# A change to a kernel

A Trainium2 kernel in raw Bass. Each change is traced through the code before it is run; then its result is given, and at the end why.

## The inputs

From the reference program:

~~~python
D_MODEL = 1024
BATCH = 1
SEQ = 512
DEPTH = 2
CHUNK = 64
N_META = 16
SSM_GROUP = 16
SSM_GROUPS = D_MODEL // SSM_GROUP
SSM_STATE = 64
SSM_DT_MIN = 1e-3
SSM_DT_MAX = 1e-1
N_HEADS = 16
N_KV_HEADS = 4
HEAD_DIM = 64
Q_PER_KV = N_HEADS // N_KV_HEADS
WINDOW = 128
WINDOW_CHUNKS = WINDOW // CHUNK
QKV_DIM = (N_HEADS + 2 * N_KV_HEADS) * HEAD_DIM
D_FF = -(-8 * D_MODEL // (3 * 256)) * 256
RMS_EPS = 1e-5
NEG_INF = -1e30
kernel_name = "interleaved_s5_swa_sink_hybrid"
_drawn_inputs = setup_inputs
def setup_inputs(seed: int = 0) -> dict:
    key = jax.random.key(seed)
    ks = jax.random.split(key, 24)
    n_ssm = (DEPTH + 1) // 2
    n_att = DEPTH // 2
    f32 = jnp.float32
    nrm = lambda k, shape, s: jax.random.normal(k, shape, f32) * s
    n_idx = jnp.arange(SSM_STATE, dtype=f32)
    return {
        "x": nrm(ks[0], (BATCH, SEQ, D_MODEL), 1.0),
        "meta_tokens": nrm(ks[1], (N_META, D_MODEL), 1.0),
        "ln_mix": 1.0 + nrm(ks[2], (DEPTH, D_MODEL), 0.02),
        "ln_ffn": 1.0 + nrm(ks[3], (DEPTH, D_MODEL), 0.02),
        "ssm_lam_re": -0.5 + nrm(ks[4], (n_ssm, SSM_GROUPS, SSM_STATE), 0.01),
        "ssm_lam_im": math.pi * n_idx[None, None, :] + nrm(ks[5], (n_ssm, SSM_GROUPS, SSM_STATE), 0.01),
        "ssm_log_dt": jax.random.uniform(ks[6], (n_ssm, SSM_GROUPS), f32,
                                         minval=math.log(SSM_DT_MIN), maxval=math.log(SSM_DT_MAX)),
        "ssm_b_re": nrm(ks[7], (n_ssm, SSM_GROUPS, SSM_STATE, SSM_GROUP), (2 * SSM_GROUP) ** -0.5),
        "ssm_b_im": nrm(ks[8], (n_ssm, SSM_GROUPS, SSM_STATE, SSM_GROUP), (2 * SSM_GROUP) ** -0.5),
        "ssm_c_re": nrm(ks[9], (n_ssm, SSM_GROUPS, SSM_GROUP, SSM_STATE), SSM_STATE ** -0.5),
        "ssm_c_im": nrm(ks[10], (n_ssm, SSM_GROUPS, SSM_GROUP, SSM_STATE), SSM_STATE ** -0.5),
        "ssm_d": nrm(ks[11], (n_ssm, D_MODEL), 1.0),
        "ssm_w_glu_a": nrm(ks[12], (n_ssm, D_MODEL, D_MODEL), D_MODEL ** -0.5),
        "ssm_w_glu_b": nrm(ks[13], (n_ssm, D_MODEL, D_MODEL), D_MODEL ** -0.5),
        "attn_w_qkv": nrm(ks[14], (n_att, D_MODEL, QKV_DIM), D_MODEL ** -0.5),
        "attn_b_qkv": nrm(ks[15], (n_att, QKV_DIM), 0.02),
        "attn_sinks": nrm(ks[16], (n_att, N_HEADS), 0.5),
        "attn_w_o": nrm(ks[17], (n_att, N_HEADS * HEAD_DIM, D_MODEL), (N_HEADS * HEAD_DIM) ** -0.5),
        "attn_b_o": nrm(ks[18], (n_att, D_MODEL), 0.02),
        "ffn_w_gate": nrm(ks[19], (DEPTH, D_MODEL, D_FF), D_MODEL ** -0.5),
        "ffn_w_up": nrm(ks[20], (DEPTH, D_MODEL, D_FF), D_MODEL ** -0.5),
        "ffn_w_down": nrm(ks[21], (DEPTH, D_FF, D_MODEL), D_FF ** -0.5),
        "ln_f": 1.0 + nrm(ks[22], (D_MODEL,), 0.02),
    }
def setup_inputs(seed=0):
    import zlib
    import numpy as np
    out = dict(_drawn_inputs(seed))
    spreads = {}
    factors = {'ln_mix': 5.061,
     'ln_ffn': 2.93,
     'ssm_lam_re': 64.0,
     'attn_b_qkv': 2.863,
     'attn_sinks': 64.0,
     'attn_b_o': 19.821,
     'ln_f': 7.964}
    for name, (base, spread) in spreads.items():
        noise = np.random.default_rng([zlib.crc32(name.encode()), seed]).standard_normal(out[name].shape)
        drawn = base * np.exp(spread * noise) if base else spread * noise
        out[name] = __import__('jax').numpy.asarray(drawn.astype(out[name].dtype))
    for name, factor in factors.items():
        out[name] = (out[name] * factor).astype(out[name].dtype)
    return out
~~~

## The kernel

This version passes the check below. Parts that the changes do not touch are left out, as marked.

~~~python
import math
from contextlib import ExitStack
import concourse.bass as bass
from concourse import mybir
F32 = mybir.dt.float32
F32R = mybir.dt.float32r
ALU = mybir.AluOpType
ACT = mybir.ActivationFunctionType
AX_X = mybir.AxisListType.X
P = 128
D = 1024
KB = D // P
SEQ, META = 512, 16
L = SEQ + META
HALF = L // 2
EPS = 1e-5
# ... lines 17 to 34 left out
BLOCKS = SEQ // QB
BAND = 2 * CHUNK
WIN = META + BAND
WINDOWS = SEQ // CHUNK - 1
HALVES = ((0, 0), (0, 1), (1, 0), (1, 1))
ROWS = 32
STEPS = KV_HEADS * BLOCKS
GLU_EARLY = 6
# ... lines 43 to 48 stand in the diff
FF = -(-8 * D // (3 * 256)) * 256
FB = FF // P
DOWN_TILES = ((0, 6), (6, 6), (12, 5), (17, 5))
QUAD_GLU, N_GLU = 0, 4
QUAD_UP = (4, 28)
N_UP = FB // 2
QUAD_DOWN = (QUAD_UP[0] + N_UP, QUAD_UP[1] + N_UP)
N_DOWN = 4
QUAD_KV = QUAD_DOWN[0] + 2 * N_DOWN
# ... lines 58 to 62 left out
STREAM_LINE, STREAM_SHIFT = 512, 256
FIRST = 256
def trunk(nc, x, meta_tokens, ln_mix, ln_ffn, lam_re, lam_im, log_dt, b_re, b_im, c_re, c_im,
          ssm_d, w_glu_a, w_glu_b, w_qkv, b_qkv, sinks, w_o, b_o, w_gate, w_up, w_down, ln_f, out):
    ctx = ExitStack()
    with ctx:
# ... lines 69 to 73 left out
        def sem(name):
            return ctx.enter_context(nc.semaphore(name))
        residual = sb("residual", [P, KB, L])
# ... lines 77 to 85 left out
        w_high = sb("w_high", [P, 2, KB, P], F32R, align=STREAM_LINE)
# ... lines 87 to 90 left out
        w_low = sb("w_low", [P, 2, KB, P], F32R, align=STREAM_LINE)
        diag_mask = sb("diag_mask", [2 * GROUP, GROUP])
        ident = sb("ident", [P, P])
        ones = sb("ones", [P, P])
        neg_half = sb("neg_half", [P, 8])
# ... lines 96 to 99 left out
        mean_sq = sb("mean_sq", [P, 8])
        rstd = sb("rstd", [P, 8])
        banks = ctx.enter_context(nc.psum_tensor("banks", [P, 8, 512], F32))
# ... lines 103 to 119 left out
        gate = sb("gate", [P, 2, L])
        prod = sb("prod", [P, 2, L])
        square = sb("square", [P, L])
        sq_sum = sb("sq_sum", [P, L])
        rstd_row = sb("rstd_row", [P, L])
        diag = sb("diag", [P, L])
        tokens = ExitStack()
# ... lines 127 to 185 left out
        out_row = sb("out_row", [P, 4, D], scope=fin)
# ... lines 187 to 194 left out
        scaled = sb("scaled", [P, KB, L], scope=last_input)
# ... lines 196 to 202 left out
        raw_loaded = [sem("raw_loaded0"), sem("raw_loaded1")]
        rows_loaded, consts_loaded, gain_loaded = sem("rows_loaded"), sem("consts_loaded"), sem("gain_loaded")
        bc_loaded = [sem(f"bc_loaded{i}") for i in range(4)]
        x_loaded = [sem(f"x_loaded{i}") for i in range(4)]
        toep_placed, keys_swapped, out_stored = sem("toep_placed"), sem("keys_swapped"), sem("out_stored")
        w_rounded, w_split, w_used = sem("w_rounded"), sem("w_split"), sem("w_used")
        gate_ready, gate_scaled, pre_ready = sem("gate_ready"), sem("gate_scaled"), sem("pre_ready")
        up_taken, added, a_rounded, a_split = sem("up_taken"), sem("added"), sem("a_rounded"), sem("a_split")
        squared, sq_added = sem("squared"), sem("sq_added")
        mean_summed, mean_taken, rstd_ready = sem("mean_summed"), sem("mean_taken"), sem("rstd_ready")
        diag_ready, rstd_spread, rstd_copied = sem("diag_ready"), sem("rstd_spread"), sem("rstd_copied")
        x_rounded, x_split = sem("x_rounded"), sem("x_split")
        dve_step, pool_step = sem("dve_step"), sem("pool_step")
        consts_made, dt_ready, mag_ready, lam_ready = sem("consts_made"), sem("dt_ready"), sem("mag_ready"), sem("lam_ready")
        dt_arg, mag_arg, angle_ready, trig_ready, rows_ready = sem("dt_arg"), sem("mag_arg"), sem("angle_ready"), sem("trig_ready"), sem("rows_ready")
        vecs_t, vecs_ready, rows_t = sem("vecs_t"), sem("vecs_ready"), sem("rows_t")
        nat_tr, nat_copied, nat_ready, c_copied = sem("nat_tr"), sem("nat_copied"), sem("nat_ready"), sem("c_copied")
        x_squared, mean_ready0, rstd0 = sem("x_squared"), sem("mean_ready0"), sem("rstd0")
        res_t, res_copied, u_normed, u_tr, u_copied = sem("res_t"), sem("res_copied"), sem("u_normed"), sem("u_tr"), sem("u_copied")
        coarse_ready, rows_cleared, side_ready, starts_ready = sem("coarse_ready"), sem("rows_cleared"), sem("side_ready"), sem("starts_ready")
        inj_ready, inj_tr, inj_copied = sem("inj_ready"), sem("inj_tr"), sem("inj_copied")
        turn_ready, read_ready = sem("turn_ready"), sem("read_ready")
        v_ready, k_ready, k_copied, zeros_made = sem("v_ready"), sem("k_ready"), sem("k_copied"), sem("zeros_made")
        d_ready, state_ready, y_ready, gelu_ready, y_stored, bbar_placed = sem("d_ready"), sem("state_ready"), sem("y_ready"), sem("gelu_ready"), sem("y_stored"), sem("bbar_placed")
        y_placed = [sem("y_placed0"), sem("y_placed1")]
        gt_rounded, gt_split, pairs_cleared = sem("gt_rounded"), sem("gt_split"), sem("pairs_cleared")
        fine_ready, powers_ready, k_stored, zeros_stored = sem("fine_ready"), sem("powers_ready"), sem("k_stored"), sem("zeros_stored")
        kv_scaled, kv_ready, pads_cleared, v_tr, v_rows_ready = sem("kv_scaled"), sem("kv_ready"), sem("pads_cleared"), sem("v_tr"), sem("v_rows_ready")
        q_scaled, q_ready, scores_ready, shifted, prob_ready = sem("q_scaled"), sem("q_ready"), sem("scores_ready"), sem("shifted"), sem("prob_ready")
# ... lines 232 to 240 stand in the diff
            return banks[:, 2:4, 0:PB * CS]
        def parts_of(n):
            return [(0, FIRST, 512 - FIRST), (FIRST, L - FIRST, 0)] if n == L else [(META, SEQ, 0)]
        def bank_view(first, n):
            if n != L:
                return banks[:, first, 0:SEQ]
            return banks[:, first:first + 2, :].rearrange("p b c -> p (b c)")[:, 512 - FIRST:512 - FIRST + L]
        def tokens_of(ap, n):
            return ap if n == L else ap[:, META:L]
        def layer_rows(full, short, m, n):
            return rows(full, m, 0, L) if n == L else rows(short, m, 0, SEQ)
        def cols(ap, n):
            return ap.rearrange("p (h c) -> p h c", h=2) if n == L else ap[:, META:L]
        def norm_tiles(n):
            return (88, 6, 0) if n == L else (128, 4, META)
        def rows(ap, m, a=0, e=L):
            return ap[:, m, a:e] if isinstance(m, int) else ap[:, bass.ds(m, 1), a:e].rearrange("p o c -> p (o c)")
        def gain_of(name, m):
            return vecs[:, VEC[name] + m:VEC[name] + m + 1] if isinstance(m, int) else vecs[:, bass.ds(m + VEC[name], 1)]
# ... lines 260 to 271 left out
        def _(sp):
            def load_tile(quad, tile, src, rows=KB, wait=True):
                if wait:
                    sp.wait_ge(w_split, 4 * quad + 2 * tile - 2)
                sp.dma_start(raw[:, tile, 0:rows, :], src).then_inc(raw_loaded[tile], 16)
# ... lines 277 to 299 left out
            for i in range(4):
# ... lines 301 to 305 left out
                sp.dma_start(xt[META // T:C, 2 * i:2 * i + 2, :], xv[:, 2 * i:2 * i + 2, :]).then_inc(x_loaded[i], 16)
                sp.dma_start(xt[0:META // T, 2 * i:2 * i + 2, :], mv[:, 2 * i:2 * i + 2, :]).then_inc(x_loaded[i], 16)
# ... lines 308 to 357 left out
            for j in range(4):
                sp.wait_ge(out_left, j + 1)
                sp.wait_ge(out_right, j + 1)
                sp.dma_start(out[0, j * P:(j + 1) * P, :], out_row[:, j, :]).then_inc(out_stored, 16)
            sp.wait_ge(out_stored, 64)
        @block.gpsimd
        def _(pool):
# ... lines 365 to 377 left out
            nc.gpsimd.tensor_tensor(dt_row[:], two[0:PAIRS, 0:2], dt_log2[:], ALU.pow).then_inc(dt_ready, 1)
            pool.wait_ge(mag_arg, 1)
            nc.gpsimd.tensor_tensor(col["mag"][:], two[:], cols_in[:, 2], ALU.pow).then_inc(mag_ready, 1)
# ... lines 381 to 383 left out
            nc.gpsimd.tensor_tensor(rstd[0:C, 0:T], mean_sq[0:C, 0:T], neg_half[0:C, 0:T], ALU.pow).then_inc(rstd0, 1)
            def turns(b):
# ... lines 386 to 397 left out
                nc.gpsimd.tensor_tensor(grid, grid, cross.rearrange("p n a f -> p n (a f)"), ALU.add).then_inc(turn_ready, 1)
            def reads(b):
                pr = slice(b * PB, (b + 1) * PB)
# ... lines 401 to 406 left out
                l_re, l_im = (tab[:, pr].rearrange("p r i t -> p (r i) t").unsqueeze(3).to_broadcast(shape) for tab in (power_re, power_im))
                nc.gpsimd.tensor_tensor(table, c, l_re, ALU.mult)
                step(nc.gpsimd.tensor_tensor(cross, c_x, l_im, ALU.mult))
                flat_table = table.rearrange("p n t q -> p n (t q)")
                nc.gpsimd.tensor_tensor(flat_table, flat_table, cross.rearrange("p n t q -> p n (t q)"), ALU.add).then_inc(read_ready, 1)
            pool.wait_ge(c_copied, 2)
# ... lines 413 to 420 stand in the diff
            for b in range(1, BATCHES):
                reads(b)
                turns(b)
            def norm(index, n):
                tt, nt, _ = norm_tiles(n)
                pool.wait_ge(mean_taken, index + 1)
                nc.gpsimd.tensor_tensor(rstd[0:tt, 0:nt], mean_sq[0:tt, 0:nt], neg_half[0:tt, 0:nt],
                                        ALU.pow).then_inc(rstd_ready, 1)
            def feed_forward(layer, n, it0):
                a, e = (0, L) if n == L else (META, L)
                with pool.Fori(0, N_UP, 1) as i:
                    for j in range(2):
                        pool.wait_ge(gate_ready, 2 * i + (2 * it0 + j + 1))
                        nc.gpsimd.tensor_tensor(gate[:, j, a:e], gate[:, j, a:e], rstd_row[:, a:e], ALU.mult).then_inc(gate_scaled, 1)
            norm(0, L)
            feed_forward(0, L, N_GLU)
            norm(1, L)
            pool.wait_ge(w_used, 4 * QUAD_KV)
# ... lines 439 to 445 stand in the diff
                quad, off = quad + off // 4, off % 4
                slot, j = off // 2, off % 2
                act.wait_ge(raw_loaded[slot], 16 * (quad + 1))
                if wait:
                    act.wait_ge(w_used, 4 * quad + off + 1 - wait)
                nc.scalar.copy(high[:, j], raw[:, slot, :, j * P:(j + 1) * P]).then_inc(w_rounded, 1)
# ... lines 452 to 454 left out
            def squares(s):
# ... lines 456 to 458 left out
                nc.scalar.activation(banks[0:C, 6:8, :], xt[:, s, :].rearrange("c (h n) -> c h n", h=2), ACT.Square, accum_out=mean_sq[0:C, s:s + 1]).then_inc(x_squared, 1)
            res_v = residual[:].rearrange("p k (c s) -> p k c s", s=T)
# ... lines 461 to 497 left out
            act.wait_ge(nat_ready, 1)
# ... lines 499 to 515 left out
            def side(b):
# ... lines 517 to 573 left out
            for b in range(BATCHES - 1):
# ... lines 575 to 582 left out
                elif b == BATCHES - 2:
                    round_weights(QUAD_GLU, 1, wait=0)
# ... lines 585 to 589 left out
                if b == BATCHES - 4:
                    round_weights(QUAD_GLU, 0, wait=0)
                if b + 2 == BATCHES - 1:
                    lags(BATCHES - 1)
            for b in range(BATCHES - 2, BATCHES):
                gelu(b)
                store_outputs(b)
                if b == BATCHES - 1:
                    round_input(b - 1)
                    round_weights(QUAD_GLU, 2, wait=0, high=g_high)
# ... lines 600 to 602 left out
            round_weights(QUAD_GLU, 3, wait=0, high=g_high)
            round_input(BATCHES - 1)
            def updated(k, m, n, gain):
                act.wait_ge(added, k + 1)
                act.wait_ge(sq_added, k)
                a, e = (0, L) if n == L else (META, L)
                if gain != "ln_f":
                    x_m = rows(x1_high, m, 0, SEQ) if gain == "ln_ffn1" else rows(x_high, m, a, e)
                    nc.scalar.mul(x_m, rows(residual, m, a, e), gain_of(gain, m)).then_inc(x_rounded, 1)
                nc.scalar.activation(square[:, a:e], rows(residual, m, a, e), ACT.Square).then_inc(squared, 1)
            def gated(quad, it, func, n):
                for j in range(2):
                    act.wait_ge(w_used, 4 * quad + j + 1)
                    if it > 0:
                        act.wait_ge(up_taken, 2 * it - 1 + j)
                    nc.scalar.activation(tokens_of(gate[:, j], n), bank_view(2 * j, n), func).then_inc(gate_ready, 1)
                    if it > 0:
                        round_weights(quad, 2 + j)
                for j in range(2):
                    round_weights(quad, 4 + j, wait=2 if it > 0 else 4)
# ... lines 623 to 626 left out
            def spread_norm(index, n):
                act.wait_ge(rstd_spread, index + 1)
                nc.scalar.copy(cols(rstd_row[:], n), rstd_banks(n)).then_inc(rstd_copied, 1)
            def feed_forward(layer, n, it0, adds0, index, gain):
                a, e = (0, L) if n == L else (META, L)
                def up(i, first=False):
                    quad = QUAD_UP[layer] + i
                    for j in range(2):
# ... lines 635 to 637 left out
                        act.wait_ge(pre_ready, 2 * i + (2 * N_UP * layer + j + 1))
                        nc.scalar.activation(gate[:, j, a:e], gate[:, j, a:e], ACT.Silu).then_inc(gate_ready, 1)
                    for j in range(2):
                        round_weights(quad, 4 + j)
                        act.wait_ge(up_taken, 2 * i + (2 * it0 + j + 1))
                        nc.scalar.copy(layer_rows(a_high, a1_high, 2 * i + j, n), prod[:, j, a:e]).then_inc(a_rounded, 1)
                def down(i, last):
                    quad = QUAD_DOWN[layer] + 2 * i
                    for off in range(6):
                        round_weights(quad, 2 + off)
                    for j in range(2):
                        if not last:
                            round_weights(quad, 8 + j)
                        updated(2 * i + (adds0 + j), 2 * i + j, n, gain)
                up(0, first=True)
                with act.Fori(1, N_UP, 1) as i:
                    up(i)
                if layer == 0:
                    with act.Fori(0, N_DOWN, 1) as i:
                        down(i, False)
# ... lines 658 to 664 stand in the diff
                if off == 0:
                    spread_norm(1, L)
                act.wait_ge(kv_scaled, off + 1)
                dst = k_t[:, off, 0, :] if off < 2 else v_t[:, off - 2, :]
                first = VEC["b_qkv"] + HEADS * HD // P + off
                nc.scalar.activation(dst, (gate if off < 2 else prod)[:, off % 2, :], ACT.Identity,
                                     bias=vecs[:, first:first + 1]).then_inc(kv_ready, 1)
            def query_block(i):
# ... lines 673 to 676 left out
                nc.scalar.activation(q_t[:, kv % 2, j, :], gate[:, j, 0:SEQ], ACT.Identity, scale=SCALE,
                                     bias=q_bias[:, i:i + 1]).then_inc(q_ready, 1)
            def exponentials(s):
                b = s % BLOCKS
                act.wait_ge(shifted, s + 1)
                for h, c in HALVES:
                    w = META + CHUNK if b == 0 and c == 0 else WIN
# ... lines 684 to 702 left out
            for h in range(2):
                ins = nc.scalar.copy(v_meta[h * ROWS:h * ROWS + META, :], banks[h * ROWS:h * ROWS + META, 2, 0:KV_HEADS * HD])
            ins.then_inc(v_rows_ready, 1)
            round_weights(QUAD_Q, 4)
            query_block(2)
            for s in range(STEPS + 2):
# ... lines 709 to 712 left out
                if s >= 2:
                    out_high(s - 2)
                if s % 2 and s < QUERY_STEPS:
                    i = FIRST_QUERIES + s // 2
                    round_weights(QUAD_Q, 2 + i)
                    query_block(i)
            for m in range(KB):
# ... lines 720 to 729 stand in the diff
            def mark(ins):
                ins.then_inc(dve_step, 1)
                steps[0] += 1
            def step(ins):
                mark(ins)
                dve.wait_ge(dve_step, steps[0])
            def split_weights(quad, off, high=w_high, low=w_low):
                quad, off = quad + off // 4, off % 4
                slot, j = off // 2, off % 2
                dve.wait_ge(w_rounded, 4 * quad + (off + 1))
                nc.vector.tensor_tensor(low[:, j], raw[:, slot, :, j * P:(j + 1) * P], high[:, j],
                                        ALU.subtract).then_inc(w_split, 1)
            TT, TS, STT = nc.vector.tensor_tensor, nc.vector.tensor_scalar, nc.vector.scalar_tensor_tensor
            r = {k: v[:] for k, v in row.items()}
            dve.wait_ge(rows_loaded, 48)
            TS(dt_log2[:], dt_log[:], LOG2E, None, ALU.mult).then_inc(dt_arg, 1)
            step(TS(r["lam_re"], r["lam_re"], -1e-4, None, ALU.min))
# ... lines 747 to 759 left out
            TS(r["turns"], r["angle"], 1.0 / (2 * math.pi), ROUND, ALU.mult, ALU.add).then_inc(mag_arg, 1)
# ... lines 761 to 767 left out
            TS(r["abs_angle"], r["abs_angle"], -1.0, math.pi / 2, ALU.mult, ALU.add).then_inc(angle_ready, 1)
# ... lines 769 to 837 left out
            TS(mean_sq[0:C, 0:T], mean_sq[0:C, 0:T], 1.0 / D, EPS, ALU.mult, ALU.add).then_inc(mean_ready0, 1)
# ... lines 839 to 851 left out
            TS(power_im[:, :, 1], by_pair[:, 1], -1.0, None, ALU.mult).then_inc(powers_ready, 1)
# ... lines 853 to 867 left out
            TT(nat["b_im"][:], nat["b_im"][:], nat_t, ALU.add).then_inc(nat_ready, 1)
            dve.wait_ge(nat_ready, 1)
# ... lines 870 to 899 left out
            for b in range(BATCHES):
# ... lines 901 to 919 left out
                TT(out[:, 1], v[:, 1], cross[:, 0], ALU.add).then_inc(state_ready, 1)
# ... lines 921 to 936 left out
            def updated(k, m, n, gain):
                a, e = (0, L) if n == L else (META, L)
                if gain != "ln_f":
                    dve.wait_ge(x_rounded, k + 1)
                    high, low = (x1_high, x1_low) if gain == "ln_ffn1" else (x_high, x_low)
# ... lines 942 to 944 left out
                else:
                    dve.wait_ge(added, k + 1)
                    TS(rows(scaled, m, a, e), rows(residual, m, a, e), gain_of(gain, m), None, ALU.mult).then_inc(scaled_ready, 1)
                dve.wait_ge(squared, k + 1)
                TT(sq_sum[:, a:e], sq_sum[:, a:e], square[:, a:e], ALU.add).then_inc(sq_added, 1)
            for i in range(N_GLU):
                quad = QUAD_GLU + i
                for j in range(2):
                    split_weights(quad, (2 if i > 0 else 4) + j)
                for j in range(2):
                    dve.wait_ge(w_used, 4 * quad + 2 + j + 1)
                    dve.wait_ge(gate_ready, 2 * i + j + 1)
                    TT(prod[:, j], bank_view(4 + 2 * j, L), gate[:, j], ALU.mult).then_inc(up_taken, 1)
                    dve.wait_ge(up_taken, 2 * i + j + 1)
                    res = residual[:, 2 * i + j].rearrange("p (c s) -> p s c", s=T)
                    TT(res, res, prod[:, j].rearrange("p (s c) -> p s c", s=T), ALU.add).then_inc(added, 1)
                    if i > 0:
                        split_weights(quad, 4 + j)
                for j in range(2):
                    updated(2 * i + j, 2 * i + j, L, "ln_ffn0")
# ... lines 965 to 978 stand in the diff
                    quad = QUAD_UP[layer] + i
                    for j in range(2):
                        if first and j == 0:
                            split_weights(quad, 2)
                            dve.wait_ge(rstd_copied, index + 1)
                        dve.wait_ge(w_used, 4 * quad + (j + 1))
                        TT(tokens_of(gate[:, j], n), bank_view(2 * j, n), tokens_of(rstd_row[:], n), ALU.mult).then_inc(pre_ready, 1)
                        if not (first and j == 0):
                            split_weights(quad, 2 + j)
                    for j in range(2):
                        dve.wait_ge(w_used, 4 * quad + (2 + j + 1))
                        dve.wait_ge(gate_scaled, 2 * i + (2 * N_UP * layer + j + 1))
                        TT(tokens_of(prod[:, j], n), bank_view(4 + 2 * j, n), tokens_of(gate[:, j], n), ALU.mult).then_inc(up_taken, 1)
                        split_weights(quad, 4 + j)
                        dve.wait_ge(a_rounded, 2 * i + (2 * N_UP * layer + j + 1))
                        TT(layer_rows(a_low, a1_low, 2 * i + j, n), prod[:, j, a:e], layer_rows(a_high, a1_high, 2 * i + j, n),
                           ALU.subtract).then_inc(a_split, 1)
                def down(i, last):
                    quad = QUAD_DOWN[layer] + 2 * i
                    for off in range(6):
                        split_weights(quad, 2 + off)
                    for j in range(2):
                        dve.wait_ge(w_used, 4 * quad + (6 + j + 1))
                        r_m = rows(residual, 2 * i + j)
                        TT(tokens_of(r_m, n), tokens_of(r_m, n), bank_view(2 * j, n), ALU.add).then_inc(added, 1)
                        if not last:
                            split_weights(quad, 8 + j)
                        updated(2 * i + (adds0 + j), 2 * i + j, n, gain)
                up(0, first=True)
                with dve.Fori(1, N_UP, 1) as i:
                    up(i)
                if layer == 0:
                    with dve.Fori(0, N_DOWN, 1) as i:
                        down(i, False)
# ... lines 1013 to 1019 stand in the diff
            for j in range(2):
                TS(neg_sink[j * HD:(j + 1) * HD], sink_row[j * HD:(j + 1) * HD].rearrange("p (k j h) -> p k j h", k=KV_HEADS, j=2)[:, :, j, :],
                   -1.0, None, ALU.mult)
            for off in range(4):
                split_weights(QUAD_KV, 2 + off)
                if off == 0:
                    dve.wait_ge(rstd_copied, 2)
                dve.wait_ge(w_used, 4 * QUAD_KV + off + 1)
                TT((gate if off < 2 else prod)[:, off % 2], bank_view(2 * off, L), rstd_row[:], ALU.mult).then_inc(kv_scaled, 1)
            def query_block(i):
                dve.wait_ge(w_used, 4 * QUAD_Q + i + 1)
# ... lines 1031 to 1034 left out
                TT(gate[:, i % 2, 0:SEQ], banks[:, i % 2, :], rstd_row[:, META:], ALU.mult).then_inc(q_scaled, 1)
# ... lines 1036 to 1047 left out
            def normalize(s):
# ... lines 1049 to 1060 left out
                TT(prob_m[:, i, :, 0:META].rearrange("p (h c) k -> p h c k", h=2), prob_e[:, :, :, 0:META],
                   denom[:, i].unsqueeze(3).to_broadcast([P, 2, 2, META]), ALU.mult).then_inc(prob_scaled, 1)
# ... lines 1063 to 1066 left out
            for i in range(FIRST_QUERIES):
                split_weights(QUAD_Q, 2 + i)
                query_block(i)
            dve.wait_ge(pads_cleared, 1)
            for s in range(STEPS + 2):
# ... lines 1072 to 1076 left out
                if s % 2 and s < QUERY_STEPS:
                    i = FIRST_QUERIES + s // 2
                    query_block(i)
                    split_weights(QUAD_Q, 2 + i)
            for m in range(KB):
                dve.wait_ge(w_used, 4 * QUAD_WO + m + 1)
                STT(residual[:, m, META:], banks[:, m % 4, 0:SEQ], vecs[:, VEC["b_o"] + m:VEC["b_o"] + m + 1],
                    residual[:, m, META:], ALU.add, ALU.add).then_inc(added, 1)
                split_weights(QUAD_WO, 2 + m)
# ... lines 1086 to 1103 stand in the diff
                    for w, xx in ((high, xh), (high, xl), (low, xh)):
                        for h, (c0, cn, b0) in enumerate(parts):
                            last_one = k == w_k + nk - 1 and w is low
                            base = -META if xx.shape[2] == SEQ else 0
                            ins = nc.tensor.matmul(banks[:, bank + h, b0:b0 + cn], w[:, j, k, :],
                                                   xx[:, first_k + k, c0 + base:c0 + base + cn],
                                                   start=start and k == 0 and w is high and xx is xh,
# ... lines 1111 to 1116 stand in the diff
                ins = nc.tensor.transpose(banks[:, 5, i * PAIRS:(i + 1) * PAIRS], row[k][:], ident[0:PAIRS, 0:PAIRS])
            ins.then_inc(rows_t, 1)
            def natural(i, k):
                pe.wait_ge(bc_loaded[i], 16 if i < 2 else 32)
                if i == 1:
                    pe.wait_ge(mag_arg, 1)
                if i >= 2:
                    pe.wait_ge(nat_copied, i - 1)
                for q in range(GROUP):
# ... lines 1126 to 1129 left out
                    ins = nc.tensor.transpose(banks[:, 4 + i % 2, q * PAIRS:(q + 1) * PAIRS], src, ident[0:PAIRS, 0:PAIRS])
# ... lines 1131 to 1162 left out
            nc.tensor.transpose(banks[:, 4, 0:VECS], vecs_row[:], ident[0:VECS, 0:VECS]).then_inc(vecs_t, 1)
# ... lines 1164 to 1235 left out
            def early_glu(off, k0, k1):
                product(QUAD_GLU, off, 0, k1 - k0, glu_high, glu_low, 2 * off, L, start=k0 == 0, stop=False, used=False,
                        w_k=k0, each=lambda k: pe.wait_ge(gt_split, k + 1))
# ... lines 1239 to 1278 left out
            def last_features(k):
                pe.wait_ge(gt_split, k + 1)
                for off in range(2):
                    product(QUAD_GLU, off, 0, 1, glu_high, glu_low, 2 * off, L, start=False, stop=k == KB - 1,
                            w_k=k, used=k == KB - 1)
            last_features(KB - 2)
            pe.wait_ge(k_copied, BATCHES)
            product(QUAD_GLU, 2, 0, GLU_AHEAD, glu_high, glu_low, 4, L, stop=False, used=False, high=g_high, low=g_low)
            last_features(KB - 1)
            product(QUAD_GLU, 2, 0, KB - GLU_AHEAD, glu_high, glu_low, 4, L, start=False, w_k=GLU_AHEAD, high=g_high, low=g_low)
            pe.wait_ge(gelu_ready, BATCHES)
            product(QUAD_GLU, 3, 0, KB, glu_high, glu_low, 6, L, high=g_high, low=g_low)
            for i in range(1, N_GLU):
                for off in range(4):
                    pe.wait_ge(gate_ready if off < 2 else up_taken, 2 * i + (off % 2 - 1))
                    product(QUAD_GLU + i, off, 0, KB, glu_high, glu_low, 2 * off, L)
            def mean(index, n):
# ... lines 1296 to 1302 stand in the diff
                tt, nt, _ = norm_tiles(n)
                pe.wait_ge(diag_ready, index + 1)
                for t in range(nt):
# ... lines 1306 to 1311 stand in the diff
                        pe.wait_ge(*bank_free[off])
                    if off == 3:
                        pe.wait_ge(rstd_copied, index + 1)
                    if off >= 2 and up_free is not None:
                        pe.wait_ge(up_taken, up_free + off - 2)
                    product(quad, off, 0, KB, *x, 2 * off, n,
                            each=(lambda k: pe.wait_ge(x_split, KB * index + k + 1)) if off == 0 else None)
                    if off == 0:
                        mean(index, n)
                    if off == 1:
                        spread(index, n)
            def feed_forward(layer, n, it0, adds0, index, bank_free):
                x = (x_high, x_low) if n == L else (x1_high, x1_low)
                acts = (a_high, a_low) if n == L else (a1_high, a1_low)
                first_quad(QUAD_UP[layer], index, n, bank_free, 2 * it0 - 1 if layer == 0 else None, x)
                with pe.Fori(1, N_UP, 1) as i:
                    for off in range(4):
                        if off < 2:
                            pe.wait_ge(pre_ready, 2 * i + (2 * N_UP * layer + off - 1))
# ... lines 1331 to 1339 stand in the diff
                        if off == 2:
                            pe.wait_ge(a_split, 2 * N_UP * (layer + 1))
# ... lines 1342 to 1349 stand in the diff
                if half != 1:
                    if i < 2:
                        pe.wait_ge(kv_scaled, 1)
                    else:
                        pe.wait_ge(q_scaled, i - 1)
                n = KB if half is None else KB // 2
                product(QUAD_Q, i, 0, n, x_high, x_low, i % 2, SEQ, start=half != 1, stop=half != 0,
                        w_k=KB // 2 if half == 1 else 0, used=half != 0)
            def scores(s):
# ... lines 1359 to 1363 left out
                for h, c in HALVES:
                    hs = slice(h * HD, (h + 1) * HD)
# ... lines 1366 to 1420 left out
            for s in range(STEPS + 2):
# ... lines 1422 to 1429 left out
                if s in WO_STEPS:
                    m, k0 = WO_STEPS[s]
                    if k0 == 0:
                        pe.wait_ge(q_scaled, KB - 1 + m)
                    pe.wait_ge(o_split, (k0 // 2 + 1) * BLOCKS)
                    product(QUAD_WO, m, 0, 2, o_high, o_low, m, SEQ, start=k0 == 0, stop=False, w_k=k0, used=False)
            pe.wait_ge(o_split, STEPS)
            for m in range(KB):
                if m >= 4:
                    pe.wait_ge(added, 2 * KB + m - 3)
                if m < 2:
                    product(QUAD_WO, m, 0, KB - WO_EARLY, o_high, o_low, m, SEQ, start=False, w_k=WO_EARLY)
# ... lines 1442 to 1458 stand in the diff
def kernel(**inputs):
    import numpy as _np
    import concourse.bacc as _bacc
    from concourse import mybir as _mybir
    from concourse.bass_utils import run_bass_kernel_spmd as _run
    nc = _bacc.Bacc("TRN2", target_bir_lowering=False, num_devices=1)
# ... lines 1465 to 1469 left out
    args.append(nc.dram_tensor("out", (1, SEQ, D), F32, kind="ExternalOutput").ap())
# ... lines 1471 to 1473 left out
~~~

## The check

Each version is built for the chip and then run in the instruction-level simulator with its race detector on. The run must end, and the outputs must be finite and agree with the reference within bounds. A version can fail by a data race, a semaphore race, a deadlock, NaN or inf, wrong values, a read of memory that it has not written, or a refusal by the build. The simulator fills memory that was never written with NaN and refuses most reads of bytes that still belong to an earlier tile. The race detector takes semaphore waits and drains, with what follows from them, as order. Queue order serves between TensorE's matmuls and transposes, except in the row-tile case below; on another engine it does not order a compute instruction's write after an earlier compute instruction's read, whatever the distance. It also counts as data races, when nothing orders them, two engines on one PSUM bank and 32-partition quadrant, reads included; two matmuls from different row tiles of one tiling mode into one bank and quadrant; and two Pool instructions in which different Q7 cores both read or both write the same 16 partitions, the cores being counted from each operand's start partition. A wait on an engine's compute instruction covers its earlier compute instructions. Most reads of SBUF or PSUM bytes last written under another tensor's name are refused, padding included.

## Change 1, to the kernel above

~~~diff
--- before.py
+++ after.py
@@ -43,6 +43,7 @@
 GLU_AHEAD = 3
 FIRST_QUERIES = 3
 QUERY_STEPS = 2 * (KB - FIRST_QUERIES)
+OUT_BANKS = ((4, 6), (5, 7), (3, 2), (0, 1))
 WO_STEPS = {QUERY_STEPS + i: (i % 2, 2 * (i // 2)) for i in range(STEPS - QUERY_STEPS)}
 WO_EARLY = 2 * (len(WO_STEPS) // 2)
 SCALE = 1.0 / math.sqrt(HD)
@@ -232,9 +233,13 @@
         prob_scaled, prob_tr, prob_t_ready = sem("prob_scaled"), sem("prob_tr"), sem("prob_t_ready")
         o_ready, o_rounded, o_split = sem("o_ready"), sem("o_rounded"), sem("o_split")
         scaled_ready, out_tr, out_left, out_right = sem("scaled_ready"), sem("out_tr"), sem("out_left"), sem("out_right")
+        half_summed = sem("half_summed")
         block = ctx.enter_context(nc.Block())
         def power_view():
             return banks[:, 5, :].rearrange("p (r i t) -> p r i t", i=2, t=T)
+        def half_columns(h):
+            c0 = h * SEQ // 2
+            return slice(META + c0, META + c0 + SEQ // 2), slice(c0, c0 + SEQ // 2)
         def u_bank(i):
             return 2 * (i % 2) if i < 4 else 6
         def state_banks():
@@ -413,8 +418,8 @@
             nc.gpsimd.tensor_copy(c_cross[:, :, 0], c_pair[:, :, 1])
             step(nc.gpsimd.tensor_copy(c_cross[:, :, 1], c_pair[:, :, 0]))
             pool.wait_ge(powers_ready, 1)
+            pool.wait_ge(nat_ready, 1)
             reads(0)
-            pool.wait_ge(nat_ready, 1)
             pool.wait_ge(fine_ready, 1)
             pool.wait_ge(coarse_ready, 1)
             turns(0)
@@ -439,7 +444,10 @@
             nc.gpsimd.memset(prob_m[:], 0.0).then_inc(pads_cleared, 1)
             norm(2, SEQ)
             feed_forward(1, SEQ, N_GLU + N_UP)
-            norm(3, SEQ)
+            for h in range(2):
+                pool.wait_ge(mean_taken, 3 + h + 1)
+                nc.gpsimd.tensor_tensor(rstd[:, 2 * h:2 * h + 2], mean_sq[:, 2 * h:2 * h + 2], neg_half[:, 2 * h:2 * h + 2],
+                                        ALU.pow).then_inc(rstd_ready, 1)
         @block.scalar
         def _(act):
             def round_weights(quad, off, wait=2, high=w_high):
@@ -658,7 +666,15 @@
                 else:
                     with act.Fori(0, N_DOWN - 1, 1) as i:
                         down(i, False)
-                    down(N_DOWN - 1, True)
+                    for off in range(6):
+                        round_weights(QUAD_DOWN[layer] + 2 * (N_DOWN - 1), 2 + off)
+                    for h in range(2):
+                        r_h, _ = half_columns(h)
+                        for j, dst in enumerate((square, gate[:, 0])):
+                            act.wait_ge(added, adds0 + KB - 2 + 2 * h + j + 1)
+                            if j == 0:
+                                act.wait_ge(sq_added, adds0 + KB - 2 + h)
+                            nc.scalar.activation(dst[:, r_h], residual[:, KB - 2 + j, r_h], ACT.Square).then_inc(squared, 1)
             feed_forward(0, L, N_GLU, KB, 0, "ln_mix1")
             for off in range(4):
                 round_weights(QUAD_KV, 2 + off)
@@ -720,10 +736,10 @@
                 round_weights(QUAD_WO, 2 + m)
                 updated(2 * KB + m, m, SEQ, "ln_ffn1")
             feed_forward(1, SEQ, N_GLU + N_UP, 3 * KB, 2, "ln_f")
-            act.wait_ge(rstd_ready, 4)
             for j in range(4):
-                act.wait_ge(out_tr, j + 1)
-                nc.scalar.mul(out_row[:, j, 0:D // 2], banks[:, 4 + j, :], rstd[:, j:j + 1]).then_inc(out_left, 1)
+                act.wait_ge(rstd_ready, 4 + j // 2)
+                act.wait_ge(out_tr, 2 * j + 1)
+                nc.scalar.mul(out_row[:, j, 0:D // 2], banks[:, OUT_BANKS[j][0], :], rstd[:, j:j + 1]).then_inc(out_left, 1)
         @block.vector
         def _(dve):
             steps = [0]
@@ -965,14 +981,15 @@
             def norm(index, n):
                 tt, nt, _ = norm_tiles(n)
                 dve.wait_ge(mean_summed, index + 1)
-                TS(mean_sq[0:tt, 0:nt], banks[0:tt, 3 if index == 3 else 7, 0:nt], 1.0 / D, EPS, ALU.mult, ALU.add).then_inc(mean_taken, 1)
-                if index == 3:
-                    return
+                TS(mean_sq[0:tt, 0:nt], banks[0:tt, 7, 0:nt], 1.0 / D, EPS, ALU.mult, ALU.add).then_inc(mean_taken, 1)
                 nc.vector.memset(sq_sum[:], 0.0)
                 dve.wait_ge(rstd_ready, index + 1)
                 for t in range(nt):
                     ins = TS(diag[0:tt, t * tt:(t + 1) * tt], ident[0:tt, 0:tt], rstd[0:tt, t:t + 1], None, ALU.mult)
                 ins.then_inc(diag_ready, 1)
+            def last_mean(h):
+                dve.wait_ge(mean_summed, 3 + h + 1)
+                TS(mean_sq[:, 2 * h:2 * h + 2], banks[:, 1, 2 * h:2 * h + 2], 1.0 / D, EPS, ALU.mult, ALU.add).then_inc(mean_taken, 1)
             def feed_forward(layer, n, it0, adds0, index, gain):
                 a, e = (0, L) if n == L else (META, L)
                 def up(i, first=False):
@@ -1013,7 +1030,21 @@
                 else:
                     with dve.Fori(0, N_DOWN - 1, 1) as i:
                         down(i, False)
-                    down(N_DOWN - 1, True)
+                    for off in range(6):
+                        split_weights(QUAD_DOWN[layer] + 2 * (N_DOWN - 1), 2 + off)
+                    for h in range(2):
+                        r_h, b_h = half_columns(h)
+                        for j in range(2):
+                            m = KB - 2 + j
+                            dve.wait_ge(half_summed, 2 * h + j + 1)
+                            TT(residual[:, m, r_h], residual[:, m, r_h], banks[:, 2 * j, b_h], ALU.add).then_inc(added, 1)
+                            dve.wait_ge(added, adds0 + KB - 2 + 2 * h + j + 1)
+                            TS(scaled[:, m, r_h], residual[:, m, r_h], gain_of(gain, m), None, ALU.mult).then_inc(scaled_ready, 1)
+                            if j == 0:
+                                dve.wait_ge(squared, adds0 + KB - 2 + 2 * h + 1)
+                                TT(sq_sum[:, r_h], sq_sum[:, r_h], square[:, r_h], ALU.add).then_inc(sq_added, 1)
+                                if h == 1:
+                                    last_mean(0)
             norm(0, L)
             feed_forward(0, L, N_GLU, KB, 0, "ln_mix1")
             norm(1, L)
@@ -1086,18 +1117,19 @@
                 updated(2 * KB + m, m, SEQ, "ln_ffn1")
             norm(2, SEQ)
             feed_forward(1, SEQ, N_GLU + N_UP, 3 * KB, 2, "ln_f")
-            norm(3, SEQ)
-            dve.wait_ge(rstd_ready, 4)
             for j in range(4):
-                dve.wait_ge(out_tr, 4 + j + 1)
-                TS(out_row[:, j, D // 2:], banks[:, j, :], rstd[:, j:j + 1], None, ALU.mult).then_inc(out_right, 1)
+                if j == 1:
+                    last_mean(1)
+                dve.wait_ge(rstd_ready, 4 + j // 2)
+                dve.wait_ge(out_tr, 2 * j + 2)
+                TS(out_row[:, j, D // 2:], banks[:, OUT_BANKS[j][1], :], rstd[:, j:j + 1], None, ALU.mult).then_inc(out_right, 1)
         @block.tensor
         def _(pe):
-            def product(quad, off, first_k, nk, xh, xl, bank, n, start=True, stop=True, each=None, w_k=0, used=True, high=w_high, low=w_low):
+            def product(quad, off, first_k, nk, xh, xl, bank, n, start=True, stop=True, each=None, w_k=0, used=True, high=w_high, low=w_low, parts=None):
                 quad, off = quad + off // 4, off % 4
                 j = off % 2
                 pe.wait_ge(w_split, 4 * quad + (off + 1))
-                parts = parts_of(n)
+                parts = parts or parts_of(n)
                 for k in range(w_k, w_k + nk):
                     if each:
                         each(k)
@@ -1111,6 +1143,7 @@
                                                    stop=stop and last_one)
                 if used:
                     ins.then_inc(w_used, 1)
+                return ins
             pe.wait_ge(consts_made, 1)
             pe.wait_ge(rows_ready, 1)
             for i, k in enumerate(("lam_re", "lam_im", "decay_arg", "angle")):
@@ -1296,7 +1329,7 @@
                 tt, nt, c0 = norm_tiles(n)
                 pe.wait_ge(sq_added, KB * (index + 1))
                 for t in range(nt):
-                    ins = nc.tensor.matmul(banks[0:tt, 3 if index == 3 else 7, t:t + 1], sq_sum[:, c0 + t * tt:c0 + (t + 1) * tt], ones[:, 0:1],
+                    ins = nc.tensor.matmul(banks[0:tt, 7, t:t + 1], sq_sum[:, c0 + t * tt:c0 + (t + 1) * tt], ones[:, 0:1],
                                            start=True, stop=True)
                 ins.then_inc(mean_summed, 1)
             def spread(index, n):
@@ -1306,6 +1339,23 @@
                     o = rstd_banks(n)[:, t // 3, (t % 3) * tt:(t % 3 + 1) * tt] if n == L else rstd_banks(n)[:, t * tt:(t + 1) * tt]
                     ins = nc.tensor.matmul(o, ones[0:tt, :], diag[0:tt, t * tt:(t + 1) * tt], start=True, stop=True)
                 ins.then_inc(rstd_spread, 1)
+            def last_mean(h):
+                pe.wait_ge(sq_added, 4 * KB - 2 + h + 1)
+                pe.wait_ge(squared, 4 * KB - 2 + 2 * h + 2)
+                for t in range(2 * h, 2 * h + 2):
+                    tokens = slice(META + t * P, META + (t + 1) * P)
+                    nc.tensor.matmul(banks[:, 1, t:t + 1], sq_sum[:, tokens], ones[:, 0:1], start=True, stop=False)
+                    ins = nc.tensor.matmul(banks[:, 1, t:t + 1], gate[:, 0, tokens], ones[:, 0:1], start=False, stop=True)
+                ins.then_inc(mean_summed, 1)
+            def out_block(j):
+                for side, bank in enumerate(OUT_BANKS[j]):
+                    pe.wait_ge(scaled_ready, KB - 2 + 2 * (j // 2) + 2)
+                    if bank == 1:
+                        pe.wait_ge(mean_taken, 5)
+                    for k in range(4):
+                        ins = nc.tensor.transpose(banks[:, bank, k * P:(k + 1) * P],
+                                                  scaled[:, 4 * side + k, META + j * P:META + (j + 1) * P], ident[:])
+                    ins.then_inc(out_tr, 1)
             def first_quad(quad, index, n, bank_free, up_free, x=(x_high, x_low)):
                 for off in range(4):
                     if off < 2:
@@ -1331,9 +1381,9 @@
                         else:
                             pe.wait_ge(up_taken, 2 * i + (2 * it0 + off % 2 - 1))
                         product(QUAD_UP[layer] + i, off, 0, KB, *x, 2 * off, n)
-                def down(i):
+                def down(i, offs=8):
                     q = QUAD_DOWN[layer] + 2 * i
-                    for off in range(8):
+                    for off in range(offs):
                         k0, nk = DOWN_TILES[off // 2]
                         if off < 2:
                             pe.wait_ge(added, 2 * i + (adds0 - 1 + off))
@@ -1342,8 +1392,22 @@
                         product(q, off, k0, nk, *acts, 2 * (off % 2), n, start=off < 2, stop=off >= 6)
                 pe.wait_ge(pre_ready, 2 * N_UP * (layer + 1))
                 pe.wait_ge(a_split, 2 * N_UP * (layer + 1) - 2)
-                with pe.Fori(0, N_DOWN, 1) as i:
-                    down(i)
+                if layer == 0:
+                    with pe.Fori(0, N_DOWN, 1) as i:
+                        down(i)
+                else:
+                    with pe.Fori(0, N_DOWN - 1, 1) as i:
+                        down(i)
+                    down(N_DOWN - 1, 6)
+                    k0, nk = DOWN_TILES[3]
+                    for h in range(2):
+                        r_h, b_h = half_columns(h)
+                        for j in range(2):
+                            if h == 1 and j == 1:
+                                last_mean(0)
+                                out_block(0)
+                            product(QUAD_DOWN[layer] + 2 * (N_DOWN - 1), 6 + j, k0, nk, *acts, 2 * j, n, start=False,
+                                    used=False, parts=[(r_h.start, SEQ // 2, b_h.start)]).then_inc(half_summed, 1)
             feed_forward(0, L, N_GLU, KB, 0, [(gate_ready, 2 * N_GLU - 1), (gate_ready, 2 * N_GLU)])
             first_quad(QUAD_KV, 1, L, [(added, 2 * KB - 1), (added, 2 * KB)], None)
             def query_block(i, half=None):
@@ -1442,17 +1506,10 @@
                 else:
                     product(QUAD_WO, m, 0, KB, o_high, o_low, m % 4, SEQ)
             feed_forward(1, SEQ, N_GLU + N_UP, 3 * KB, 2, [(added, 2 * KB + 5), (added, 2 * KB + 7)])
-            for h in range(2):
-                pe.wait_ge(scaled_ready, 4 * (h + 1))
-                if h == 1:
-                    mean(3, SEQ)
-                for j in range(4):
-                    if h == 1 and j == 3:
-                        pe.wait_ge(mean_taken, 4)
-                    for k in range(4):
-                        ins = nc.tensor.transpose(banks[:, 4 * (1 - h) + j, k * P:(k + 1) * P],
-                                                  scaled[:, 4 * h + k, META + j * P:META + (j + 1) * P], ident[:])
-                    ins.then_inc(out_tr, 1)
+            out_block(1)
+            last_mean(1)
+            out_block(2)
+            out_block(3)
 _INS = ["x", "meta_tokens", "ln_mix", "ln_ffn", "ssm_lam_re", "ssm_lam_im", "ssm_log_dt", "ssm_b_re", "ssm_b_im",
         "ssm_c_re", "ssm_c_im", "ssm_d", "ssm_w_glu_a", "ssm_w_glu_b", "attn_w_qkv", "attn_b_qkv", "attn_sinks",
         "attn_w_o", "attn_b_o", "ffn_w_gate", "ffn_w_up", "ffn_w_down", "ln_f"]
~~~

### Trace

**Step 1. Hunks in order.**
- `OUT_BANKS` gives the two PSUM banks of each output token block.
- `half_summed` is a new semaphore. `half_columns(h)` gives residual columns 16+256h and bank columns 256h, 256 wide.
- Pool: the `nat_ready` wait moves ahead of `reads(0)`. `norm(3)` becomes two halves over columns 2h:2h+2 of `mean_sq` and `rstd`.
- ACT: the last `down` is unrolled, and squares go to `square` (m=6) and `gate[:, 0]` (m=7) by halves. Output waits become `rstd_ready` 4 + j//2 and `out_tr` 2j+1.
- DVE: index 3 leaves `norm`, `last_mean(h)` reads bank 1, and the last pair is added by halves. Output waits change likewise.
- PE: `product` gains `parts` and returns `ins`. `last_mean`, `out_block` and the half products into banks 0 and 2 are new. The tail becomes blocks 1, 2, 3 with `last_mean(1)`.

**Step 2. Constants.** FF = 2816, FB = 22 and N_UP = 11. QUAD_DOWN = (15, 39), so the last down pair uses quads 45 and 46. For layer 1, adds0 = 24.
After the loop over i = 0..2, `added`, `squared` and `sq_added` stand at 30, and `scaled_ready` stands at 6.

**Step 3. Pool's moved wait.** Is `nat_ready` reachable without `reads(0)`? DVE raises it with `TT(nat["b_im"]...)`, soon after `powers_ready`. Lines 853 to 867 are left out, so whether anything between them needs Pool is not visible. The printed lines show no such need, and the move only makes `reads(0)` later.

**Step 4. Counters of the last pair.** DVE raises `added` to 31, 32, 33, 34. ACT waits for exactly 30+2h+j+1.
At j=0 ACT waits `sq_added` 30+h: 30 holds at once, and 31 comes from DVE at h=0, j=0.
DVE waits `squared` 31 and 33, which are ACT's (0,0) and (1,0). ACT's order is 31 (0,0), 32 (0,1), 33 (1,0), 34 (1,1), so the counts agree.
PE's `last_mean(0)` needs `sq_added` 31 and `squared` 32. `last_mean(1)` needs 32 and 34. Both are reachable.

**Step 5. Is there a cycle around `last_mean(0)`?** DVE stops at h=1, j=0 for `mean_summed` 4. PE gives it just before the product (1,1), after `sq_added` 31 and `squared` 32, both from h=0.
`out_block(0)` then needs `scaled_ready` 8, reached at h=0, j=1. DVE then waits `half_summed` 4, from the following product. No cycle appears.

**Step 6. The sums.** `sq_sum` holds m=0..6 for the half, and `gate[:, 0]` holds the m=7 squares. Each mean column gets a `start=True` matmul on `sq_sum`, then a `start=False` one on `gate`, before the next column's start. The PSUM page says a start clears bits over the bank but no data, so finished columns survive.
Is `gate` free when ACT writes it? `added` 32 covers DVE's earlier reads of it, and Pool's multiplies preceded those. The h=1 write uses other columns than PE's h=0 read.

**Step 7. The half products and their banks.** The calls are `product(..., 6 + j, ..., 2 * j, ..., start=False, used=False, parts=[(r_h.start, 256, b_h.start)])`.
PE's order is:
- (0,0): bank 0, columns 0:256, `half_summed` 1
- (0,1): bank 2, columns 0:256, `half_summed` 2
- (1,0): bank 0, columns 256:512, `half_summed` 3
- `last_mean(0)`, `out_block(0)`
- (1,1): bank 2, columns 256:512, `half_summed` 4

DVE, after `half_summed` 1, runs `TT(residual..., banks[:, 0, 0:256], ALU.add)`. Does PE's (1,0) write to bank 0 wait for that read?
Inside `product` the only unconditional wait is `pe.wait_ge(w_split, 4 * quad + (off + 1))`. Here quad 45 with off 6 becomes quad 46, off 2, so the wait is `w_split` 187. The (0,0) call already waited for that value, and DVE's splits precede its bank read, so it says nothing about the read.
`each` is None. The loop line `if h == 1 and j == 1` puts `last_mean(0)` after this product, not before it. No wait on `added` 31 stands between (0,0) and (1,0).

**Step 8. Could another path order it?** The only PE instruction between them is product (0,1), with `w_split` 188, also satisfied by splits traced before the halves. Anything following DVE's read (`added` 31, `scaled_ready` 7, `sq_added` 31) is first waited for by PE in `last_mean(0)`.
So DVE's read of bank 0, all four quadrants, and PE's 15 matmuls into bank 0, all four quadrants, are unordered. The columns are disjoint, but the PSUM page makes the collision a matter of bank and quadrant, not address. The stated check counts it as a data race.

**Step 9. Bank 2.** For (1,1), PE has waited `squared` 32, which follows ACT's wait for `added` 32, which is DVE's read of bank 2. That pair is ordered, which sharpens the contrast with bank 0.

**Step 10. Bank 1.** DVE's `last_mean(0)` reads bank 1, and PE's `last_mean(1)` writes it later. `sq_added` 32 precedes DVE's read in program order and would not cover it. `squared` 34 follows `added` 34, issued after that read, and closes it. The block 3 transposes into bank 1 wait `mean_taken` 5.

**Step 11. Other output banks.** Banks 4 to 7 were read by DVE before the down phase, with `a_split` waits between. Banks 2 and 0 in blocks 2 and 3 follow `scaled_ready` 10, after DVE's h=1 adds.
`out_tr` reaches 2j+1 for the left side and 2j+2 for the right, matching ACT and DVE. `rstd_ready` 4 and 5 match Pool's two halves. DVE's `last_mean(1)` sits before its j=1 and needs `mean_summed` 5, which needs nothing later from DVE.

**Step 12. Weighing.** Counts, values and waits otherwise hold together, with no deadlock seen. The fault is the h=1, j=0 product into bank 0 beside DVE's read of that bank's first half. No printed wait orders them, on any schedule. While PE runs (0,1) DVE may finish in time, but a detector working from waits would still report it. Forecast: a data race on PSUM bank 0.

Verdict before the run: it fails with a data race (chance of passing: 6 in 100).

### Result

The version failed with a data race.

~~~text
PsumBankConflict: PSUM bank conflict (core 0): PE WRITE(banks) and the earlier DVE READ(banks) both use PSUM bank 0, partitions 0-31, and nothing orders them: the earlier instruction is DVE instruction #832 and engine PE is only synchronized with DVE instructions through #831.
Prior Instruction I-3039 : DVE TensorTensor wait:S[half_summed]>=1 out=[dt.float32@residual_set+3184:[[4224, 128], [1, 256]]] in=[dt.float32@residual_set+3184:[[4224, 128], [1, 256]], dt.float32@banks_set:[[4096, 128], [1, 256]]] op=AluOpType.add  update:S[added]++1
Current Instruction I-7351 :  PE Matmult wait:S[w_split]>=187 out=[dt.float32@banks_set+256:[[4096, 128], [1, 256]]] in=[dt.float32r@a1_high_set+8960:[[11264, 128], [1, 256]], dt.float32r@w_high_set:[[2048, 128], [1, 128]]] start_tensor_calc=False stop_tensor_calc=False tile_size=(128, 128) tile_position=(0, 0) 
~~~

## Trying a fix

Step 7 found this fault: instruction 832 is DVE's add after `half_summed` 1, reading bank 0; PE's matmul behind `w_split` 187 starts the h=1, j=0 product there, synchronized only through 831. The repair makes PE wait for `added` 31 before that product.

~~~diff
--- before.py
+++ after.py
@@ -1404,4 +1404,6 @@
                         r_h, b_h = half_columns(h)
                         for j in range(2):
+                            if h == 1 and j == 0:
+                                pe.wait_ge(added, adds0 + KB - 2 + 1)
                             if h == 1 and j == 1:
                                 last_mean(0)
~~~

The wait is for 24 + 8 - 2 + 1 = 31, which DVE's add reaches from `half_summed` 1 alone, so it orders the bank 0 read and makes no cycle. Bank 2 is ordered through `squared` 32, bank 1 through `squared` 34. The remaining risk is hidden storage: the placement of `out_row` is left out. That risk is moderate; the counts otherwise agree. Chance of passing: 82 in 100.

The patched version stopped with an error in the simulator.

~~~text
RuntimeError: I-7352: start=False matmul into banks outside an open accumulation group in that PSUM bank (none started, already stopped, or the data belongs to another group): missing start=True?
~~~

### A second try, on top of the first

The bank 0 race no longer shows; a second fault behind it does. I-7352 is most likely the first matmul of the h=1, j=0 product, one past the earlier I-7351 because of the added wait. Tiles 0 to 2 open one group in bank 0. The h=0 product keeps the default `stop=True`, so its last matmul closes that group, and the h=1 product then issues `start=False` into a bank with none open. Bank 2 has the same slip at j=1. The change's column halves within one bank set it off. `start=True` would drop the sums, and a withheld stop would have DVE read an open group. The repair gives each half its own bank, 2j+h, from the first tile on; the mean moves to bank 0, free once `sq_added` reaches 31, and the added wait goes.

~~~diff
--- before.py
+++ after.py
@@ -240,5 +240,5 @@
         def half_columns(h):
             c0 = h * SEQ // 2
-            return slice(META + c0, META + c0 + SEQ // 2), slice(c0, c0 + SEQ // 2)
+            return slice(META + c0, META + c0 + SEQ // 2), slice(0, SEQ // 2)
         def u_bank(i):
             return 2 * (i % 2) if i < 4 else 6
@@ -990,5 +990,5 @@
             def last_mean(h):
                 dve.wait_ge(mean_summed, 3 + h + 1)
-                TS(mean_sq[:, 2 * h:2 * h + 2], banks[:, 1, 2 * h:2 * h + 2], 1.0 / D, EPS, ALU.mult, ALU.add).then_inc(mean_taken, 1)
+                TS(mean_sq[:, 2 * h:2 * h + 2], banks[:, 0, 2 * h:2 * h + 2], 1.0 / D, EPS, ALU.mult, ALU.add).then_inc(mean_taken, 1)
             def feed_forward(layer, n, it0, adds0, index, gain):
                 a, e = (0, L) if n == L else (META, L)
@@ -1038,5 +1038,5 @@
                             m = KB - 2 + j
                             dve.wait_ge(half_summed, 2 * h + j + 1)
-                            TT(residual[:, m, r_h], residual[:, m, r_h], banks[:, 2 * j, b_h], ALU.add).then_inc(added, 1)
+                            TT(residual[:, m, r_h], residual[:, m, r_h], banks[:, 2 * j + h, b_h], ALU.add).then_inc(added, 1)
                             dve.wait_ge(added, adds0 + KB - 2 + 2 * h + j + 1)
                             TS(scaled[:, m, r_h], residual[:, m, r_h], gain_of(gain, m), None, ALU.mult).then_inc(scaled_ready, 1)
@@ -1345,11 +1345,11 @@
                 for t in range(2 * h, 2 * h + 2):
                     tokens = slice(META + t * P, META + (t + 1) * P)
-                    nc.tensor.matmul(banks[:, 1, t:t + 1], sq_sum[:, tokens], ones[:, 0:1], start=True, stop=False)
-                    ins = nc.tensor.matmul(banks[:, 1, t:t + 1], gate[:, 0, tokens], ones[:, 0:1], start=False, stop=True)
+                    nc.tensor.matmul(banks[:, 0, t:t + 1], sq_sum[:, tokens], ones[:, 0:1], start=True, stop=False)
+                    ins = nc.tensor.matmul(banks[:, 0, t:t + 1], gate[:, 0, tokens], ones[:, 0:1], start=False, stop=True)
                 ins.then_inc(mean_summed, 1)
             def out_block(j):
                 for side, bank in enumerate(OUT_BANKS[j]):
                     pe.wait_ge(scaled_ready, KB - 2 + 2 * (j // 2) + 2)
-                    if bank == 1:
+                    if bank == 0:
                         pe.wait_ge(mean_taken, 5)
                     for k in range(4):
@@ -1382,5 +1382,5 @@
                             pe.wait_ge(up_taken, 2 * i + (2 * it0 + off % 2 - 1))
                         product(QUAD_UP[layer] + i, off, 0, KB, *x, 2 * off, n)
-                def down(i, offs=8):
+                def down(i, offs=8, parts=None):
                     q = QUAD_DOWN[layer] + 2 * i
                     for off in range(offs):
@@ -1390,5 +1390,5 @@
                         if off == 2:
                             pe.wait_ge(a_split, 2 * N_UP * (layer + 1))
-                        product(q, off, k0, nk, *acts, 2 * (off % 2), n, start=off < 2, stop=off >= 6)
+                        product(q, off, k0, nk, *acts, 2 * (off % 2), n, start=off < 2, stop=off >= 6, parts=parts)
                 pe.wait_ge(pre_ready, 2 * N_UP * (layer + 1))
                 pe.wait_ge(a_split, 2 * N_UP * (layer + 1) - 2)
@@ -1399,15 +1399,13 @@
                     with pe.Fori(0, N_DOWN - 1, 1) as i:
                         down(i)
-                    down(N_DOWN - 1, 6)
+                    down(N_DOWN - 1, 6, [(META, SEQ // 2, 0), (META + SEQ // 2, SEQ // 2, 0)])
                     k0, nk = DOWN_TILES[3]
                     for h in range(2):
                         r_h, b_h = half_columns(h)
                         for j in range(2):
-                            if h == 1 and j == 0:
-                                pe.wait_ge(added, adds0 + KB - 2 + 1)
                             if h == 1 and j == 1:
                                 last_mean(0)
                                 out_block(0)
-                            product(QUAD_DOWN[layer] + 2 * (N_DOWN - 1), 6 + j, k0, nk, *acts, 2 * j, n, start=False,
+                            product(QUAD_DOWN[layer] + 2 * (N_DOWN - 1), 6 + j, k0, nk, *acts, 2 * j + h, n, start=False,
                                     used=False, parts=[(r_h.start, SEQ // 2, b_h.start)]).then_inc(half_summed, 1)
             feed_forward(0, L, N_GLU, KB, 0, [(gate_ready, 2 * N_GLU - 1), (gate_ready, 2 * N_GLU)])
~~~

Each of banks 0 to 3 now gets one start and one stop in the last pair, and DVE reads only closed groups. The h=1 products write banks 1 and 3 while DVE reads 0 and 2. `last_mean(1)` in bank 0 follows DVE's mean read through `squared` 34, and block 3's transposes wait for `mean_taken` 5. `scaled_ready` 10 covers banks 1 to 3. The left-out placement of `out_row` remains the main risk. Chance of passing: 80 in 100.

The patched version passed the check.

The pass confirms that separate banks for the halves, with the mean in bank 0, meet the check; no chip ran it. The bank 0 race is cured, not hidden: PE and DVE now use different banks during the halves, with no added wait. The cost is that tiles 0 to 2 of the last pair issue two 256-column matmuls for each former 512-column one. The worry over `out_row`, whose placement is left out, did not show. No run tested the other hunks alone.

## Why change 1 failed

The deciding rule, in the check and the PSUM page, goes by bank and 32-partition quadrant; disjoint columns do not help. Before the change DVE read each bank whole after its last product, and the tail's `scaled_ready` waits held PE off.

The second fault has its own rule, the simulator's: in this kernel a matmul with `start=False` needs an open accumulation group in its bank and 32-partition quadrants, and its `stop=True` closes the group for all columns of the bank in the quadrants it writes, columns not yet finished included. By the PSUM page the stop flag has no observable effect on hardware, so this one is a matter of the simulator's group accounting.

On a chip, the PSUM page measures a TensorE write against a VectorE read, even at disjoint columns, as an error with wrong read data when they overlap. Whether product (0,1) is long enough to prevent overlap is not run.

The trace in hindsight. Step 7 decided the race, with step 8 closing the other paths. The recounts hold: 3 × 5 = 15 matmuls, `added` 31 to 34, `scaled_ready` 8 and 10.

Step 3 rested on left-out lines around `nat_ready`. The failing run reached the last down products, which wait through `a_split` on `gate_scaled` that Pool raises after `reads(0)`, so the moved wait did not block in the simulator.

The trace named no second fault. Step 7 quotes `start=False` for the half products but does not ask which group each continues; `stop` keeps its default there, so the h=0 product ends the group that the h=1 product needs. Step 6 looked at starts only for the mean. Step 12 gives the race as the one fault and so leaves this one out. The patched version keeps step 10's argument for the mean's reader, `squared` 34, with bank 0 in place of bank 1.

To carry over. When a product is split so that one half is read while the next is computed, check that the halves lie in different PSUM banks or different 32-partition quadrants, or that waits, direct or through another engine, put PE's next write to the same bank and quadrant after the read; disjoint columns do not count. For the simulator, check too that each half's `start=False` matmuls continue a group that no earlier `stop=True` in that bank has closed.
